# A change to a kernel

A Trainium2 kernel in Tile for eight cores. Each change is traced through the code before it is run; then its result is given, and at the end why.

## The inputs

From the reference program:

~~~python
D_MODEL = 1024
BATCH = 1
SEQ = 256
DEPTH = 2
GRID_W = 64
CTX_LEN = 256
MIX_WIDTH = 2 * D_MODEL
SSD_WIDTH = D_MODEL
SSD_HEAD_DIM = 64
SSD_HEADS = SSD_WIDTH // SSD_HEAD_DIM
SSD_GROUPS = 2
SSD_HPG = SSD_HEADS // SSD_GROUPS
SSD_STATE = 128
SSD_CHUNK = 128
CONV_K = 3
CONV_CH = SSD_WIDTH + 2 * SSD_GROUPS * SSD_STATE
GLA_HEADS = 4
GLA_V_WIDTH = MIX_WIDTH - SSD_WIDTH
GLA_K_WIDTH = GLA_V_WIDTH // 2
GLA_DK = GLA_K_WIDTH // GLA_HEADS
GLA_DV = GLA_V_WIDTH // GLA_HEADS
GLA_GATE_RANK = 16
GLA_GATE_NORM = 16.0
GLA_CHUNK = 64
D_FF = 4 * D_MODEL
EPS = 1e-6
IN_COLS = (2 * SSD_WIDTH + 2 * SSD_GROUPS * SSD_STATE + 2 * SSD_HEADS
           + 2 * GLA_K_WIDTH + 2 * GLA_V_WIDTH + 2 * GLA_GATE_RANK)
kernel_name = 'hybrid_ssd_gla_prefix_dit_block'
_drawn_inputs = setup_float32
def setup_float32(seed: int = 0) -> dict:
    key = jax.random.key(0)
    ks = jax.random.split(key, 24)
    D = D_MODEL
    f32 = jnp.float32
    def nrm(k, shape, scale):
        return jax.random.normal(k, shape, f32) * scale
    dt0 = jnp.exp(jax.random.uniform(ks[10], (DEPTH, 2, SSD_HEADS), f32)
                  * (math.log(0.1) - math.log(0.001)) + math.log(0.001))
    return {
        'x': nrm(ks[0], (BATCH, SEQ, D), 1.0),
        'c': nrm(ks[1], (BATCH, D), 1.0),
        'ctx': nrm(ks[2], (BATCH, CTX_LEN, D), 1.0),
        'c_ctx': nrm(ks[3], (D,), 1.0),
        'w_ada': nrm(ks[4], (DEPTH, D, 6 * D), 0.5 * D ** -0.5),
        'b_ada': nrm(ks[5], (DEPTH, 6 * D), 0.02),
        'norm1_g': 1.0 + nrm(ks[6], (DEPTH, D), 0.02),
        'w_in': nrm(ks[7], (DEPTH, D, IN_COLS), D ** -0.5),
        'conv_w': nrm(ks[8], (DEPTH, CONV_K, CONV_K, CONV_CH), 1.0 / CONV_K),
        'conv_b': nrm(ks[9], (DEPTH, CONV_CH), 0.02),
        'dt_bias': dt0 + jnp.log(-jnp.expm1(-dt0)),
        'a_log': jnp.log(jax.random.uniform(ks[11], (DEPTH, 2, SSD_HEADS), f32, minval=1.0, maxval=16.0)),
        'd_skip': 1.0 + nrm(ks[12], (DEPTH, 2, SSD_HEADS), 0.02),
        'ssd_norm_g': 1.0 + nrm(ks[13], (DEPTH, SSD_WIDTH), 0.02),
        'gla_w2': nrm(ks[14], (DEPTH, 2, GLA_GATE_RANK, GLA_K_WIDTH), GLA_GATE_RANK ** -0.5),
        'gla_b2': nrm(ks[15], (DEPTH, 2, GLA_K_WIDTH), 0.02),
        'gla_norm_g': 1.0 + nrm(ks[16], (DEPTH, GLA_DV), 0.02),
        'w_out': nrm(ks[17], (DEPTH, MIX_WIDTH, D), MIX_WIDTH ** -0.5),
        'norm2_g': 1.0 + nrm(ks[18], (DEPTH, D), 0.02),
        'w_ff1': nrm(ks[19], (DEPTH, D, D_FF), D ** -0.5),
        'w_ff2': nrm(ks[20], (DEPTH, D_FF, D), D_FF ** -0.5),
        'final_norm_g': 1.0 + nrm(ks[21], (D,), 0.02),
    }
def setup_float32(seed=0):
    import zlib
    import numpy as np
    out = dict(_drawn_inputs(seed))
    spreads = {}
    factors = {'norm1_g': 4.978,
     'conv_b': 26.261,
     'd_skip': 200.0,
     'ssd_norm_g': 52.018,
     'gla_b2': 8.0,
     'gla_norm_g': 26.95,
     'norm2_g': 12.348,
     'final_norm_g': 20.732}
    for name, (base, spread) in spreads.items():
        noise = np.random.default_rng([zlib.crc32(name.encode()), seed]).standard_normal(out[name].shape)
        drawn = base * np.exp(spread * noise) if base else spread * noise
        out[name] = __import__('jax').numpy.asarray(drawn.astype(out[name].dtype))
    for name, factor in factors.items():
        out[name] = (out[name] * factor).astype(out[name].dtype)
    return out
def setup_inputs():
    return {k: jnp.asarray(v).astype(jnp.bfloat16) for k, v in setup_float32(0).items()}
~~~

## The kernel

This version passes the check below. Parts that the changes do not touch are left out, as marked.

~~~python
import numpy as np
import ml_dtypes
from concourse import mybir
import concourse.bass as bass
BF = mybir.dt.bfloat16
F32 = mybir.dt.float32
U8 = mybir.dt.uint8
AF = mybir.ActivationFunctionType
OP = mybir.AluOpType
AX = mybir.AxisListType
G8 = [list(range(8))]
EPS = 1e-6
# ... lines 13 to 28 left out
def _consts():
# ... lines 30 to 44 left out
    cb = np.concatenate([ms.reshape(128, 128), rm, im] + [q.astype(np.float32) for q in sq], axis=1).astype(ml_dtypes.bfloat16)
# ... lines 46 to 51 left out
    return ca, cb, mg.reshape(128, 256)
class Eng:
    def __init__(self, eng, key, strict, pin):
        self.eng, self.key, self.strict, self.pin, self.last = eng, key, strict, pin, None
    def __getattr__(self, name):
        f = getattr(self.eng, name)
        def call(*a, **k):
            i = f(*a, **k)
            if self.key in self.strict and self.last is not None:
# ... lines 61 to 69 left out
def kernel(tc, ins, outs):
    nc = tc.nc
    P_ = nc.gpsimd
# ... lines 73 to 75 left out
        tc.add_manual_dep(a.ins, b.ins.name, NOSYNC, reason=why)
    strict = set()
    V, S_, T_ = Eng(nc.vector, "V", strict, after), Eng(nc.scalar, "S", strict, after), Eng(nc.tensor, "T", strict, after)
# ... lines 79 to 86 left out
    ca, cb, mg = _consts()
    d_ca = nc.inline_tensor(ca, name="own_ca")
    d_cb = nc.inline_tensor(cb, name="own_cb")
    d_mg = nc.inline_tensor(mg, name="own_mg")
    with tc.sbuf_pool(name="per", bufs=1) as per, tc.sbuf_pool(name="wk", bufs=2) as wk, \
# ... lines 92 to 96 left out
        def WT(shape, dt, name):
            nb = int(np.prod(shape[1:])) * (4 if dt == F32 else 2)
            if name.startswith(OWN):
                return wk.tile(shape, dt, name=name, tag=name, bufs=1)
            if nb <= 512:
                return wk.tile(shape, dt, name=name, tag=name, bufs=2)
            tag, b = ("k1", 6) if nb <= 1024 else ("k2", 4) if nb <= 2048 else ("k4", 2)
            tag += str(cur["s"])
            return wk.tile(shape, dt, name=name, tag=tag, bufs=b)
        def PS(name, dt=F32, small=False, shape=(128, 512), s=None):
            if "alt" in cur:
                cur["alt"] = s = 1 - cur["alt"]
            tag, b = ("ps0", 4) if small or (cur["s"] if s is None else s) == 0 else ("ps1", 4)
# ... lines 110 to 137 left out
        for dst, src in ((rows2[0:8, :], ins["final_norm_g"][:].rearrange("(k p) -> k p", p=128)),
# ... lines 139 to 141 left out
            P_.dma_start(out=dst, in_=src)
# ... lines 143 to 151 left out
        def load_ada(l, part, sel=None, held=None):
            lo, hi, tg = (0, 2048, "wadaA") if part == 0 else (2048, 6144, "wadaB")
            if (l, part) not in wada:
                wada[l, part] = PT([128, hi - lo], BF, tg)
            st = 1024 if l else 2048
            for n, c0 in enumerate(range(lo, hi, st)):
                if sel is not None and n not in sel:
                    continue
                i = paced(Y_.dma_start(out=wada[l, part][:, c0 - lo:c0 - lo + st], in_=ins["w_ada"][l, :, c0:c0 + st]))
# ... lines 161 to 165 left out
        P_.dma_start(out=rows1[0:96, :], in_=ins["b_ada"][:, :].rearrange("l (k p) -> (l k) p", p=128))
        P_.dma_start(out=rows1[96:112, :], in_=ins["norm1_g"][:, :].rearrange("l (k p) -> (l k) p", p=128))
        P_.dma_start(out=rows1[112:128, :], in_=ins["norm2_g"][:, :].rearrange("l (k p) -> (l k) p", p=128))
# ... lines 169 to 192 left out
        def load_win(l, names, held=None):
            src = ins["w_in"][l, :, :].rearrange("(k p) n -> p k n", p=128)
            for n in names:
# ... lines 196 to 204 left out
                else:
                    if n in ("B", "C"):
                        off = (pid // 4) * 128 + SEC[n]
                    elif n in ("q", "k"):
# ... lines 209 to 220 left out
        def load_wout(l, part=(0, 1), held=None):
            if len(wout) == l:
                wout.append([PT([128, 8, 1024], BF, f"wout{j}") for j in range(2)])
            for j in part:
# ... lines 225 to 294 left out
        def TA(out, in_, func, **kw):
            kind = KIND[func]
            if tab["kind"] != kind:
# ... lines 298 to 300 left out
                if tab["load"] is not None:
                    after(ld, tab["load"], "act table phase")
                tab.update(kind=kind, load=ld, ops=[])
            i = S_.activation(out=out, in_=in_, func=func, **kw)
# ... lines 305 to 313 left out
        strict.add("T")
# ... lines 315 to 317 left out
        V.tensor_scalar(out=cmx[:], in0=csr[:], scalar1=-80.0, scalar2=None, op0=OP.max)
        cex = PT([128, 2], F32, "cex")
        TA(out=cex[:], in_=cmx[:], func=AF.Exp, scale=-1.0)
# ... lines 321 to 323 left out
        TA(out=csg[:], in_=cln[:], func=AF.Exp, scale=-1.0)
        V.tensor_tensor(out=cs[:], in0=csr[:], in1=csg[:], op=OP.mult)
        def ada_mm(ps, off, l, part, behind=None):
            n = 16 if part == 0 else 32
            for t in range(n):
                i = mm(ps, ps[:, off + 2 * t:off + 2 * t + 2], wada[l, part][:, t * 128:(t + 1) * 128], cs[:], True, True)
                if behind is not None and t == 0:
# ... lines 331 to 336 left out
        V.scalar_tensor_tensor(out=xsq[:], in0=xt[:], scalar=1.0, in1=xt[:], op0=OP.mult, op1=OP.mult, accum_out=xss[:])
        xln = PT([64, 1], F32, "xln")
        TA(out=xln[:], in_=xss[:], func=AF.Ln, scale=1.0 / 1024, bias=epsd[0:64, :])
        xrs = PT([64, 1], F32, "xrs")
        TA(out=xrs[:], in_=xln[:], func=AF.Exp, scale=-0.5)
# ... lines 342 to 346 left out
        V.tensor_scalar(out=xh[:], in0=xt[:], scalar1=xrs[:], scalar2=None, op0=OP.mult)
# ... lines 348 to 370 left out
        def ada_ex(ps, n, key, mid=None, behind=None):
# ... lines 372 to 374 left out
            if behind is not None:
# ... lines 376 to 382 left out
            def fin(l, part, off, stage=None):
                c0, c1 = (0, 2) if part == 0 else (2, 6)
                w = (c1 - c0) * 16
                if stage in (None, 0):
                    V.tensor_reduce(out=sm[:, off:off + w], in_=g[:, :, off:off + w].rearrange("p r f -> p f r"), axis=AX.X, op=OP.add)
                if stage == 0:
                    return
                V.tensor_tensor(out=mod[l][:, c0:c1, :, :], in0=sm[:, off:off + w].rearrange("p (c k s) -> p c k s", c=c1 - c0, s=2),
                                in1=bc(p1[:, l * 48 + c0 * 8:l * 48 + c1 * 8].rearrange("p (c k) -> p c k", k=8), 3, 2), op=OP.add)
            return fin
        gsc = {}
        def mkG(l, which):
# ... lines 395 to 398 left out
            V.tensor_scalar(out=t1[:], in0=mod[l][:, ch, :, :], scalar1=1.0, scalar2=None, op0=OP.add)
# ... lines 400 to 405 left out
        for s in range(2):
            for k in range(8):
                sc, sh_ = gsc[0, 0][:, k, 1 - s:2 - s], mod[0][:, 0, k, 1 - s:2 - s]
                if k % 8 in (1, 4, 6):
                    S_.activation(out=ugn[s][:, k, :], in_=ugn[s][:, k, :], func=AF.Identity, scale=sc, bias=sh_)
                else:
                    iug = V.tensor_scalar(out=ugn[s][:, k, :], in0=ugn[s][:, k, :], scalar1=sc, scalar2=sh_, op0=OP.mult, op1=OP.add)
# ... lines 413 to 419 left out
        def mk_diag(l, behind=None, behind_s=None):
            diag[l] = PT([128, 3, 9, 128], BF, "diag")
            for tap in (4, 3, 5, 0, 1, 2, 6, 7, 8):
                for t in range(3):
                    c0 = t * 18 + l * 9 + tap
                    if (l == 0 and tap in (3, 4, 5)) or (l == 1 and t == 1):
                        i = S_.activation(out=diag[l][:, t, tap, :], in_=ident, func=AF.Identity, scale=p3[:, c0:c0 + 1])
                        if behind_s is not None:
                            after(i, behind_s, "fill")
                    else:
                        i = V.tensor_scalar(out=diag[l][:, t, tap, :], in0=ident, scalar1=p3[:, c0:c0 + 1], scalar2=None, op0=OP.mult)
                        if behind is not None:
# ... lines 432 to 439 left out
        V.tensor_scalar(out=nb2[:], in0=p2[:, 34:38], scalar1=-1.0, scalar2=None, op0=OP.mult)
        negm = PT([128, 2, 64], BF, "negm")
        i = V.tensor_scalar(out=negm[:], in0=msk, scalar1=-1.0, scalar2=1e30, op0=OP.add, op1=OP.mult)
        after(i, iug, "startup order")
        attms = [PT([128, 2, 2, 128], BF, f"attm{s}") for s in range(2)]
        for t in attms:
            P_.memset(t[:], 0.0)
        def rms_sq(s, eng="S"):
            cur["s"] = s
            sq = WT([128, 8, 32], BF, "nsq")
            if eng == "S":
                S_.activation(out=sq[:], in_=hres[s][:], func=AF.Square)
# ... lines 452 to 454 left out
        def rms_rs(sq):
# ... lines 456 to 461 left out
            TA(out=rs[:], in_=ln[:], func=AF.Exp, scale=-0.5)
            return rs
        def norm_hg(s, l, which, eng="S"):
            cur["s"] = s
            if eng == "V":
                sq = rms_sq(s, eng)
            hg = WT([128, 8, 32], F32, "nhg")
            V.tensor_tensor(out=hg[:], in0=hres[s][:], in1=bc(gsc[l, which][:, :, 1 - s], 2, 32), op=OP.mult)
            return sq if eng == "V" else rms_sq(s), hg
        def norm_mod(s, l, which, sqhg, warmup=0, split=False):
# ... lines 472 to 480 left out
            V.tensor_tensor(out=u[:].rearrange("p (k t) -> p k t", k=8), in0=h2[:], in1=bc(sh, 2, 32), op=OP.add)
# ... lines 482 to 490 left out
        def steps(gen, n=100):
            s0 = cur["s"]
            for _ in range(n):
                if next(gen, "end") == "end":
                    break
            cur["s"] = s0
# ... lines 497 to 501 left out
        class Conv:
# ... lines 503 to 507 left out
            def proj(a, n, eng, later=False):
# ... lines 509 to 512 left out
                copy = lambda: (S_.copy if eng == "S" else V.tensor_copy)(out=a.raw[:, t, :], in_=ps[:, 0:256])
                return copy if later else copy()
# ... lines 515 to 556 left out
        def phaseG(l, s, ug, g, mid=None):
# ... lines 558 to 570 left out
            V.tensor_tensor(out=dtr[:], in0=psd[:, 0:8].rearrange("p (m d h) -> p d m h", m=2, d=2),
                            in1=bc(pbr[:, 0, 4 * l:4 * l + 4].rearrange("p (d h) -> p d h", d=2), 2, 2), op=OP.add)
# ... lines 573 to 575 left out
            P_.tensor_tensor(out=mdt[:], in0=bc(msk, 2, 4), in1=bc(dt[:].rearrange("p d m h -> p d (m h)"), 3, 64), op=OP.mult)
            gab = WT([32, 256], BF, "gab")
            S_.copy(out=gab[:], in_=psg[0:32, 0:256])
# ... lines 579 to 585 left out
            for d in range(2):
                TA(out=la[:, d, :], in_=psl[:, d * 256:(d + 1) * 256], func=AF.Softplus, scale=-1.0,
# ... lines 588 to 592 left out
            V.tensor_tensor_scan(out=bcu[:, 0, :], data0=rm, data1=la[:, 0, :], initial=0.0, op0=OP.mult, op1=OP.add)
            yield
            cur["s"] = s
            V.tensor_tensor_scan(out=bcu[:, 1, ::-1], data0=rm, data1=la[:, 1, ::-1], initial=0.0, op0=OP.mult, op1=OP.add)
            g["bcu"] = bcu
        CS = {0: [0, 1, 2, 3], 1: [3, 2, 1, 0]}
        class Mix:
# ... lines 600 to 609 left out
            def kcopy(b):
                cur["s"] = b.s
                b.kt = WT([128, 256], BF, "kt")
                S_.copy(out=b.kt[:], in_=b.psk[:, 0:256])
# ... lines 614 to 618 left out
            def qcopy(b):
                cur["s"] = b.s
                b.qt = WT([128, 256], BF, "qt")
                S_.copy(out=b.qt[:], in_=b.psq[:, 0:256])
            def kq(b):
# ... lines 624 to 628 left out
                S_.copy(out=kqt[:].rearrange("p a t -> p (a t)"), in_=psk[:])
                b.kt, b.qt = kqt[:, 0, :], kqt[:, 1, :]
            def v(b, eng="S"):
# ... lines 632 to 638 left out
                (S_.copy if eng == "S" else V.tensor_copy)(out=b.vp[:], in_=psv[:, 0:256].rearrange("p (m n) -> p m n", m=2))
# ... lines 640 to 642 left out
            def cols1(b, R=True):
# ... lines 644 to 646 left out
                fl = lambda t: t[:].rearrange("p d m h -> p (d m h)")
# ... lines 648 to 651 left out
                V.tensor_copy(out=ahl[:, 0, :], in_=fl(adt))
                V.tensor_tensor(out=ahl[:, 1, :], in0=fl(adt), in1=ahl[:, 0, :], op=OP.subtract)
# ... lines 654 to 665 left out
                V.tensor_tensor(out=b.cc[:], in0=psc[:, 0:32], in1=cl[:], op=OP.add)
                b.dif = WT([128, 8], F32, "dif")
                V.tensor_tensor(out=b.dif[:], in0=b.cc[:, 8:16], in1=b.cc[:, 0:8], op=OP.subtract)
                if b.full:
# ... lines 670 to 673 left out
                    b.colsR(((0, V), (1, P_)) if R else ((1, P_),))
# ... lines 675 to 677 left out
            def cols2(b):
# ... lines 679 to 685 left out
                P_.tensor_tensor(out=b.dd[:].rearrange("p d (c i) -> p (d c) i", i=64),
                                 in0=bc(b.bl[:].rearrange("p d c -> p (d c)"), 2, 64),
                                 in1=b.bcu[:].rearrange("p d (c i) -> p (d c) i", i=64), op=OP.subtract)
            def diff(b, eng=None):
                cur["s"] = b.s
                psD = PS("psD")
                if eng == "V":
                    mm(psD, psD[:].rearrange("p (d a i) -> p d a i", d=2, a=4), ident, bc(negm[:], 2, 4), True, False)
                for x in (1, 0):
                    mm(psD, psD[:], sqf[:, 2, :], b.R[:, x, :, :].rearrange("p a i -> p (a i)"), x == 1 and eng != "V", x == 0 and eng is not None)
                if eng is not None:
# ... lines 697 to 701 left out
            def mcc(b):
                cur["s"] = b.s
                b.mc = WT([128, 2, 4, 64], F32, "mcc")
                P_.tensor_tensor(out=b.mc[:], in0=bc(b.cc[:, 0:8].rearrange("p (d a) -> p d a", d=2), 3, 64), in1=bc(negm[:], 2, 4),
                                 op=OP.subtract)
            def diff2(b):
                t = WT([128, 512], F32, "D")
                if b.l == 0:
                    V.tensor_tensor(out=t[:], in0=b.psD[:], in1=b.mc[:].rearrange("p d a i -> p (d a i)"), op=OP.subtract)
                    b.psD, b.clamped = t, True
                    return
                V.tensor_tensor(out=t[:].rearrange("p (a i) -> p a i", a=8), in0=b.psD[:].rearrange("p (a i) -> p a i", a=8),
                                in1=bc(b.cc[:, 0:8], 2, 64), op=OP.subtract)
                b.psD, b.clamped = t, True
            def exps(b):
                b.exps_a()
                b.exps_m()
            def exps_a(b):
                cur["s"] = b.s
                wst0 = WT([128, 8], F32, "wst0")
                TA(out=wst0[:], in_=b.dif[:], func=AF.Exp)
                b.dec = WT([128, 2, 2, 2, 2], F32, "dec")
                TA(out=b.dec[:].rearrange("p c d m h -> p (c d m h)"), in_=b.cc[:, 16:32], func=AF.Exp)
                if b.l == 0 or not b.full:
                    b.gdec_a()
                b.wst = WT([128, 8], F32, "wst")
                V.tensor_tensor(out=b.wst[:], in0=wst0[:], in1=b.dt[:].rearrange("p d m h -> p (d m h)"), op=OP.mult)
                b.wb = WT([128, 2, 4, 64], BF, "wb")
                P_.tensor_copy(out=b.wb[:].rearrange("p d a q -> p (d a) q"), in_=bc(b.wst[:], 2, 64))
                if b.full:
                    b.F = WT([128, 8], F32, "Fc")
                    TA(out=b.F[:], in_=b.cc[:, 0:8], func=AF.Exp)
                    if b.expmid:
                        b.expmid()
                    b.ki = WT([128, 2, 256], BF, "gei")
                    TA(out=b.ki[:], in_=b.bcu[:], func=AF.Exp, scale=1.0 / 16)
                b.ke = WT([128, 2, 256], BF, "gee")
                if not b.full:
                    TA(out=b.ke[:], in_=b.dd[:], func=AF.Exp, scale=-1.0 / 16)
                if b.full:
                    b.qd = WT([128, 2, 256], BF, "qd%d" % b.s)
                    TA(out=b.qd[:], in_=b.bcu[:], func=AF.Exp, scale=-1.0 / 16, bias=lnq[:])
                    if b.l == 1:
                        b.gdec_a()
                    TA(out=b.ke[:], in_=b.dd[:], func=AF.Exp, scale=-1.0 / 16)
                    b.M = WT([128, 2, 4, 64], BF, "em%d" % b.s)
                    if b.clamped:
                        TA(out=b.M[:].rearrange("p d a i -> p (d a i)"), in_=b.psD[:], func=AF.Exp)
                        return
                    b.D = WT([128, 8, 64], F32, "D")
                    S_.activation(out=b.D[:].rearrange("p a i -> p (a i)"), in_=b.psD[:], func=AF.Relu, scale=-1.0)
                    TA(out=b.M[:].rearrange("p d a i -> p (d a) i"), in_=b.D[:], func=AF.Exp, scale=-1.0)
            def gdec_a(b):
                b.gdec = WT([128, 2, 4], F32, "gdec")
                TA(out=b.gdec[:], in_=b.bl[:], func=AF.Exp, scale=-1.0 / 16)
            def exps_m(b, part=0, eng=None):
                if part in (0, 1):
                    V.tensor_tensor(out=b.ke[:], in0=bc(b.kt[:], 1, 2), in1=b.ke[:], op=OP.mult)
                if b.full and part in (0, 4):
                    (eng or V).tensor_tensor(out=b.ki[:], in0=bc(b.kt[:], 1, 2), in1=b.ki[:], op=OP.mult)
                if b.full and part in (0, 2):
                    (eng or V).tensor_tensor(out=b.qd[:], in0=bc(b.qt[:], 1, 2), in1=b.qd[:], op=OP.mult)
                if b.full and part in (0, 3):
                    (eng or V).tensor_tensor(out=b.M[:], in0=b.M[:], in1=b.mdt[:], op=OP.mult)
            def gstates(b, eng="S"):
                cur["s"] = b.s
                pskt = PS("pskt", BF)
                for d in range(2):
                    for m in range(2):
                        T_.transpose(pskt[:, (d * 2 + m) * 128:(d * 2 + m + 1) * 128], b.ke[:, d, m * 128:(m + 1) * 128], ident)
                keT = WT([128, 2, 2, 128], BF, "keT")
                (S_.copy if eng == "S" else V.tensor_copy)(out=keT[:].rearrange("p d m n -> p (d m n)"), in_=pskt[:])
                b.keT = keT
            def gupd(b):
                cur["s"] = b.s
                keT = b.keT
                b.psu = [PS("psu%d" % c2) for c2 in range(2)]
                for c2 in range(2):
                    sl = slice(64 * c2, 64 * c2 + 64)
                    for d in range(2):
                        for m in range(2):
                            mm(b.psu[c2], b.psu[c2][:, (2 * d + m) * 128:(2 * d + m + 1) * 128], keT[sl, d, m, :], b.vp[sl, m, :],
                               True, True)
            def grec(b, part=0):
                cur["s"] = b.s
                if part != 2:
                    b.gHc, b.gentry, b.gfin = {}, {0: {}, 1: {}}, {}
                    for d in range(2):
                        b.gHc[d], b.gentry[d][CS[d][0]] = b.prev.gfin[d] if b.prev else (None, None)
                for i in range(b.nst) if part == 0 else range(1) if part == 1 else range(1, b.nst):
                    for d in range(2):
                        c = CS[d][i]
                        last = b.s == 0 and i == 3
                        H = b.gHc[d]
                        u = b.psu[c % 2][:, (2 * d + c // 2) * 128:(2 * d + c // 2 + 1) * 128]
                        Hn = WT([128, 128], F32, "S%d%d" % (d, last))
                        if H is None:
                            V.tensor_copy(out=Hn[:], in_=u)
                        else:
                            V.scalar_tensor_tensor(out=Hn[:], in0=H, scalar=b.gdec[:, d, c:c + 1], in1=u,
                                                   op0=OP.mult, op1=OP.add)
                        b.gHc[d] = Hn[:]
                        if not (b.full or last):
                            continue
                        Hb = WT([128, 128], BF, "Sb%d%d%d" % (d, i, b.s))
                        b.pool = P_.tensor_copy(out=Hb[:], in_=Hn[:])
                        if i + 1 < 4:
                            b.gentry[d][CS[d][i + 1]] = Hb
                        if last:
                            b.gfin[d] = (Hn[:], Hb)
            def gatt(b, s=None):
                cur["s"] = b.s
                psat = PS("psat", s=s)
                for d in range(2):
                    for m in range(2):
                        sl = slice(m * 128, (m + 1) * 128)
                        mm(psat, psat[:, (d * 2 + m) * 128:(d * 2 + m + 1) * 128], b.ki[:, d, sl], b.qd[:, d, sl], True, True)
                b.attm = attms[b.s]
                V.copy_predicated(out=b.attm[:], mask=bc(mgl, 2, 2), data=psat[:].rearrange("p (d m i) -> p d m i", d=2, m=2))
            def tok(b, eng="S", xw=True):
                cur["s"] = b.s
                act = b.A.act
                psx = PS("psxb", BF)
                for t in range(2):
                    for m in range(2):
                        T_.transpose(psx[:, (2 * t + m) * 128:(2 * t + m + 1) * 128], act[:, t, m * 128:(m + 1) * 128], ident)
                b.psx = psx
                if eng:
                    b.tokc(eng)
                if xw:
                    b.tokw()
            def tokc(b, eng):
                cur["s"] = b.s
                b.xb = WT([128, 2, 2, 128], BF, "xb")
                (S_.copy if eng == "S" else V.tensor_copy)(out=b.xb[:].rearrange("p a m n -> p (a m n)"), in_=b.psx[:])
            def tokw(b):
                b.xw = WT([128, 2, 4, 64], BF, "xw")
                V.tensor_tensor(out=b.xw[:].rearrange("p d a q -> p d (a q)"), in0=bc(b.xb[:, 0, :, :].rearrange("p m n -> p (m n)"), 1, 2),
                                in1=b.wb[:].rearrange("p d a q -> p d (a q)"), op=OP.mult)
            def cb(b, eng=None):
                cur["s"] = b.s
                act = b.A.act
                pscb = PS("pscb")
                for c2 in range(2):
                    sl = slice(64 * c2, 64 * c2 + 64)
                    for m in range(2):
                        c = 2 * m + c2
                        mm(pscb, pscb[sl, m * 64:(m + 1) * 64], act[:, 1, c * 64:(c + 1) * 64], act[:, 2, c * 64:(c + 1) * 64], True, True)
                cbs = WT([128, 2, 2, 64], BF, "cbs")
                S_.copy(out=cbs[:], in_=bc(pscb[:, 0:128].rearrange("p (m i) -> p m i", m=2), 2, 2))
                (eng or V).tensor_tensor(out=b.M[:].rearrange("p d a i -> p d (a i)"), in0=b.M[:].rearrange("p d a i -> p d (a i)"),
                                in1=bc(cbs[:].rearrange("p m h i -> p (m h i)"), 1, 2), op=OP.mult)
            def states(b):
                cur["s"] = b.s
                b.pss = [PS("psst%d" % c2) for c2 in range(2)]
                for c2 in range(2):
                    sl = slice(64 * c2, 64 * c2 + 64)
                    for d in range(2):
                        for m in range(2):
                            if 2 * m + c2 in CS[d][:b.nst]:
                                mm(b.pss[c2], b.pss[c2][:, (2 * d + m) * 128:(2 * d + m + 1) * 128], b.xb[sl, 1, m, :],
                                   b.xw[sl, d, 2 * m:2 * m + 2, :].rearrange("p h q -> p (h q)"), True, True)
            def rec(b):
                cur["s"] = b.s
                Hc, b.entry, b.fin = {}, {0: {}, 1: {}}, {}
                for d in range(2):
                    Hc[d], b.entry[d][CS[d][0]] = b.prev.fin[d] if b.prev else (None, zst)
                for i in range(b.nst):
                    for d in range(2):
                        c = CS[d][i]
                        H = Hc[d]
                        last = b.s == 0 and i == 3
                        u = b.pss[c % 2][:, (2 * d + c // 2) * 128:(2 * d + c // 2 + 1) * 128]
                        Hn = WT([128, 128], F32, "H%d%d" % (d, last))
                        if H is None:
                            V.tensor_copy(out=Hn[:], in_=u)
                        else:
                            for h in range(2):
                                hs = slice(64 * h, 64 * h + 64)
                                V.scalar_tensor_tensor(out=Hn[:, hs], in0=H[:, hs], scalar=b.dec[:, c % 2, d, c // 2, h:h + 1],
                                                       in1=u[:, hs], op0=OP.mult, op1=OP.add)
                        Hc[d] = Hn[:]
                        if not (b.full or last):
                            continue
                        Hb = WT([128, 128], BF, "Hb%d%d%d" % (d, i, b.s))
                        b.pool = P_.tensor_copy(out=Hb[:], in_=Hn[:])
                        if i + 1 < 4:
                            b.entry[d][CS[d][i + 1]] = Hb
                        if last:
                            b.fin[d] = (Hn[:], Hb)
            def yo(b, s=None):
                cur["s"] = b.s
                CT = b.A.act[:, 2, :]
                b.psyo = PS("psyo", s=s)
                yo = b.psyo[:].rearrange("p (d m n) -> p d m n", d=2, m=2)
                for c2 in range(2):
                    sl = slice(64 * c2, 64 * c2 + 64)
                    for d in range(2):
                        for m in range(2):
                            c = 2 * m + c2
                            mm(b.psyo, yo[sl, d, m, :], CT[:, c * 64:(c + 1) * 64], b.entry[d][c][:], True, True)
                b.tt = WT([128, 2, 2, 128], BF, "yt")
                V.tensor_tensor(out=b.tt[:].rearrange("p d m (h q) -> p (d m h) q", h=2),
                                in0=b.psyo[:].rearrange("p (a q) -> p a q", a=8), in1=bc(b.F[:], 2, 64), op=OP.mult)
            def y0(b):
                cur["s"] = b.s
                xsT = b.A.act[:, 0, :]
                b.psy = [PS("psy%d" % c2) for c2 in range(2)]
                for c2 in range(2):
                    mm(b.psy[c2], b.psy[c2][:, 0:128].rearrange("p (m i) -> p m i", m=2), dskd[b.l][:],
                       xsT.rearrange("p (m c i) -> p m c i", m=2, c=2)[:, :, c2, :], True, False)
                for c2 in range(2):
                    sl = slice(64 * c2, 64 * c2 + 64)
                    for h in range(2):
                        hs = slice(64 * h, 64 * h + 64)
                        for m in range(2):
                            for d in range(2):
                                mm(b.psy[c2], b.psy[c2][hs, m * 64:(m + 1) * 64], b.xb[sl, 0, m, hs], b.M[sl, d, 2 * m + h, :], False, False)
            def y1(b):
                cur["s"] = b.s
                for c2 in range(2):
                    sl = slice(64 * c2, 64 * c2 + 64)
                    for m in range(2):
                        for d in range(2):
                            if b.entry[d][2 * m + c2] is not zst:
                                mm(b.psy[c2], b.psy[c2][:, m * 64:(m + 1) * 64], b.tt[sl, d, m, :], ident[sl, sl], False, False)
                pay = b.A.pay
                for c2 in range(2):
                    zv = pay[:, :, 0, :].rearrange("p (m c e) t -> p m c e t", m=2, c=2)[:, :, c2, :, :]
                    V.tensor_tensor(out=zv, in0=b.psy[c2][:, 0:128].rearrange("p (m e t) -> p m e t", m=2, e=2), in1=zv, op=OP.mult)
            def o(b, eng="S"):
                cur["s"] = b.s
                pay = b.A.pay
                pso = PS("pso")
                first = True
# ... lines 937 to 940 left out
                inter = [(d, c) for d in range(2) for c in CS[d] if b.gentry[d].get(c) is not None]
                for n_, (d, c) in enumerate(inter):
                    mm(pso, pso[:, c * 64:(c + 1) * 64], b.gentry[d][c][:], b.qd[:, d, c * 64:(c + 1) * 64], False, n_ == len(inter) - 1)
                (S_.copy if eng == "S" else V.tensor_copy)(out=pay[:, :, 1, :], in_=pso[:, 0:256].rearrange("p (r t) -> p r t", r=8))
# ... lines 945 to 949 left out
        def outproj(l, s, rec, eng="S"):
# ... lines 951 to 953 left out
            S_.activation(out=ysq[:], in_=rec[:, :, 0:2, :], func=AF.Square)
# ... lines 955 to 957 left out
            W = P_ if eng == "V" else V
# ... lines 959 to 984 left out
            TA(out=rs[:], in_=lns[:], func=AF.Exp, scale=-0.5)
# ... lines 986 to 1003 left out
            V.tensor_tensor(out=tb[:], in0=ta[:, 0, :, :], in1=ta[:, 1, :, :], op=OP.add)
            V.tensor_tensor(out=tb[:], in0=tb[:], in1=gate, op=OP.mult)
            V.tensor_tensor(out=tb[:], in0=tb[:], in1=hres[s][:], op=OP.add)
# ... lines 1007 to 1016 left out
            V.tensor_tensor(out=hres[s][:], in0=tb[:], in1=tmp[:], op=OP.add)
        class Ffn:
# ... lines 1019 to 1026 left out
            def up(f, ct, ks=range(8)):
# ... lines 1028 to 1032 left out
                if ks[-1] == 7:
                    if f.rsg is not None:
# ... lines 1035 to 1038 left out
                        S_.activation(out=rl[:], in_=t[:], func=AF.Relu, bias=f.cvec[:, ct:ct + 1])
# ... lines 1040 to 1042 left out
                    S_.activation(out=rl[:], in_=f.pf[ct][:, 0:256], func=AF.Relu)
# ... lines 1044 to 1049 left out
            def down(f, c2, ks=range(4)):
                cur["s"] = f.s
                if f.snds is None:
                    f.snds = [WT([128, 8, 32 * n], BF, "fsnd%d" % q) for q, n in enumerate(f.nct)]
                    f.svs = [t[:].rearrange("p r (c t) -> p c r t", t=32) for t in f.snds]
                two = f.split and c2 == 3
                if ks[0] == 0:
                    f.pq[c2] = [PS("psf2")] * 2 if not two else [PS("psf2"), PS("psf2")]
                for ci in range(2):
                    ct, b = 2 * c2 + ci, f.pq[c2][ci]
                    for k in ks:
                        mm(b, b[:, ci * 256:(ci + 1) * 256], wf2[f.l][:, k, ct * 128:(ct + 1) * 128], f.hid[:, k, :],
                           (two or ci == 0) and k == 0, (two or ci == 1) and k == 3)
                if ks[-1] == 3:
                    for ci in range(2):
                        ct, b = 2 * c2 + ci, f.pq[c2][ci]
                        o = f.svs[max(0, c2 - 1) if f.split else 0][:, ct if not f.split or ct < 4 else ci, :, :]
                        i_ = b[:, ci * 256:(ci + 1) * 256].rearrange("p (r t) -> p r t", r=8)
                        g_ = mod[f.l][:, 5, ct, 1 - f.s:2 - f.s]
                        if (ci if f.split and c2 > 1 else c2) % 2 == 0:
                            f.last = S_.activation(out=o, in_=i_, func=AF.Copy, scale=g_)
                        else:
                            f.last = V.tensor_scalar(out=o, in0=i_, scalar1=g_, scalar2=None, op0=OP.mult)
# ... lines 1073 to 1079 left out
            def fin(f):
# ... lines 1081 to 1086 left out
                V.tensor_tensor(out=hres[f.s][:], in0=ps[:, 0:256].rearrange("p (k t) -> p k t", k=8), in1=hres[f.s][:], op=OP.add)
        ug = ugn
        nid = PT([128, 128], BF, "nid")
        i = V.tensor_scalar(out=nid[:], in0=ident, scalar1=-1.0, scalar2=None, op0=OP.mult)
        after(i, iug, "startup order")
        zst = PT([128, 128], BF, "zst")
        V.memset(zst[:], 0.0)
        dsum = PT([128, 2], F32, "dsum")
        ids = V.tensor_tensor(out=dsum[:], in0=pb[:, :, 0], in1=pb[:, :, 1], op=OP.add)
        after(ids, iug, "startup order")
        for l in range(2):
            mk_dskd(l)
        G0 = [{}, {}]
        gG = [phaseG(0, s, ug[s], G0[s]) for s in range(2)]
        a0, a1 = [Conv(0, s, ug[s]) for s in range(2)]
        b0 = Mix(0, 0, ug[0], a0, G0[0], True)
        b1 = Mix(0, 1, ug[1], a1, G0[1], True, b0)
        strict.update("TY")
        pace["n"] = 3
        load_wout(0)
        steps(gG[0], 1)
        steps(gG[1], 1)
        steps(gG[0], 1)
        steps(gG[1], 1)
        b0.kq()
        steps(gG[0])
        steps(gG[1])
        b0.v()
        b0.cols()
        b1.cols()
        b1.kq()
        b1.v()
        a0.proj("xs", "S")
        b0.mcc()
        b0.diff("P")
        b0.diff2()
        a0.proj("B", "S")
        b1.mcc()
        b1.diff("P")
        b1.diff2()
        a0.proj("C", "S")
        b0.exps()
        b1.exps()
        b0.gstates()
        a1.proj("xs", "S")
        b0.gupd()
        b0.gatt()
        b0.grec()
        a0.conv("xs")
        a0.silu("xs")
        a1.proj("B", "S")
        for n in ("B", "C"):
            a0.conv(n)
            a0.silu(n)
        b0.tok()
        b0.cb()
        a0.zr()
        b0.states()
        b0.rec()
        a1.proj("C", "S")
        psa = PS("psada", small=True)
        ada_mm(psa, 0, 0, 1)
        ada0 = ada_ex(psa, 64, "b", behind=b0.pool)
        a1.conv("xs")
        a1.silu("xs")
        a1.conv("B")
        a1.silu("B")
        b0.y0()
        b0.yo()
        strict.update("VS")
        b1.gstates()
        a1.conv("C")
        a1.silu("C")
        ada0(0, 1, 0, 0)
        b0.y1()
        b1.tok()
        b0.o()
        b0.send()
        pace["n"] = 0
        load_ada(1, 0, None, S_.last)
        load_f1(0, S_.last)
        load_ada(1, 1, (0, 1), S_.last)
        win_alloc(1)
        b1.gupd()
        b1.cb(P_)
        b1.states()
        ada0(0, 1, 0, 1)
        b1.grec(1)
        mkG(0, 1)
        a1.zr(0, act=False)
        b1.rec()
        g0 = outproj(0, 0, b0.got, "V")
        steps(g0, 1)
        a1.zact()
        b1.gatt(0)
        b1.y0()
        b1.yo(0)
        steps(g0, 1)
        b1.grec(2)
        steps(g0, 3)
        b1.y1()
        steps(g0, 4)
        steps(g0, 2)
        b1.o()
        b1.send()
        load_ada(1, 1, (2, 3), S_.last)
        load_f2(0, S_.last)
        steps(g0, 9)
        warm(2)
        g1 = outproj(0, 1, b1.got, "V")
        steps(g1, 2)
        psa = PS("psada", small=True)
        ada_mm(psa, 0, 1, 0)
        steps(g0)
        sh = norm_hg(0, 0, 1, "V")
        steps(g1, 1)
        u2c = norm_mod(0, 0, 1, sh)
        steps(g1, 8)
        warm(2)
        ada_mm(psa, 32, 1, 1)
        ada1 = ada_ex(psa, 96, "c", behind=b1.pool)
        warm(1)
        steps(g1)
        sh = norm_hg(1, 0, 1)
        fc = Ffn(0, 0, u2c)
        fc.up(0)
        fc.up(1)
        fl = Ffn(0, 1, norm_mod(1, 0, 1, sh))
        pace["n"] = 0
        load_win(1, ("dt", "ga", "k"), V.last)
        fc.up(2)
        fc.up(3)
        dg = mk_diag(1)
        fc.down(0, range(3))
        fc.down(1, range(3))
        fc.down(0, range(3, 4))
        fc.down(1, range(3, 4))
        steps(dg, 2)
        fc.down(2)
        steps(dg, 1)
        fc.down(3)
        fc.send()
        load_win(1, ("v", "xs", "B"), fc.last)
        ada1(1, 0, 0)
        mkG(1, 0)
        ada1(1, 1, 32)
        mkG(1, 1)
        for ct in range(3):
            fl.up(ct)
        fc.fin()
        sh = norm_hg(0, 1, 0)
        fl.up(3)
        ugc = norm_mod(0, 1, 0, sh)
        load_win(1, ("q",), V.last)
        for c2 in range(4):
            fl.down(c2)
            steps(dg, 1 + c2 % 2)
        fl.send()
        load_win(1, ("C", "z"), fl.last)
        steps(dg)
        Gc, Gl = {}, {}
        cur["alt"] = 0
        aC, gC = Conv(1, 0, ugc), phaseG(1, 0, ugc, Gc)
        bC = Mix(1, 0, ugc, aC, Gc, False)
        steps(gC, 1)
        bC.k()
        steps(gC, 1)
        bC.kcopy()
        bC.cols1()
        steps(gC, 1)
        fl.fin()
        sh = norm_hg(1, 1, 0, "V")
        steps(gC)
        bC.cols2()
        bC.v("S")
        ugl = norm_mod(1, 1, 0, sh)
        pace["n"] = 3
        load_win(1, ("r",), V.last)
        load_wout(1)
        load_f1(1)
        aC.proj("xs", "V")
        aC.proj("B", "V")
        bC.exps()
        aC.conv("xs")
        aC.conv("B")
        bC.gstates("V")
        aC.silu("xs")
        aC.silu("B")
        aL, gL = Conv(1, 1, ugl), phaseG(1, 1, ugl, Gl, lambda: bC.tok(None, xw=False))
        bL = Mix(1, 1, ugl, aL, Gl, True, bC)
        bL.colmid = lambda: bC.tokc("V")
        bL.expmid = bL.kcopy
        warm(1)
        bC.gupd()
        steps(gL, 1)
        bC.grec(1)
        bL.k(range(4))
        steps(gL, 1)
        bC.grec(2)
        bL.cols1(False)
        bL.k(range(4, 8))
        steps(gL)
        bL.cols2()
        bL.colsR()
        aL.proj("xs", "V")
        bC.tokw()
        cp = aL.proj("B", "V", True)
        bL.diff("V")
        bL.diff2()
        cp()
        bL.exps_a()
        bL.exps_m(1)
        bL.exps_m(3, P_)
        bL.exps_m(4, P_)
        bC.states()
        bC.rec()
        aL.conv("xs")
        aL.conv("B")
        aL.silu("xs")
        aL.silu("B")
        bL.v("S")
        bL.tok()
        bL.gstates("S")
        aL.proj("C", "V")
        bL.states()
        bL.gupd()
        aL.conv("C")
        aL.silu("C")
        bL.rec()
        bL.q()
        bL.qcopy()
        bL.grec(1)
        bL.exps_m(2)
        bL.cb()
        bL.yo()
        aL.one("z")
        bL.grec(2)
        bL.gatt()
# ... lines 1325 to 1330 left out
        V.tensor_copy(out=shl[:, :, 0], in_=sh_)
        V.tensor_tensor(out=shl[:, :, 1], in0=sh_, in1=shl[:, :, 0], op=OP.subtract)
# ... lines 1333 to 1336 left out
        steps(outproj(1, 1, bL.got))
# ... lines 1338 to 1345 left out
        V.tensor_tensor(out=u[:].rearrange("p (k t) -> p k t", k=8), in0=hres[1][:], in1=bc(gsc[1, 1][:, :, 0], 2, 32), op=OP.mult)
# ... lines 1347 to 1350 left out
        V.tensor_copy(out=cv0[:], in_=psv[:, 0:8:2])
        cvec = PT([128, 4], F32, "cvec")
        V.tensor_tensor(out=cvec[:], in0=psv[:, 1:8:2], in1=cv0[:], op=OP.add)
# ... lines 1354 to 1364 left out
        for k in range(4):
            for c2 in range(2):
                f.down(c2, range(k, k + 1))
        f.down(2)
        f.down(3)
# ... lines 1370 to 1373 left out
        S_.activation(out=sq[:], in_=hres[1][:], func=AF.Square)
        hg = WT([128, 8, 32], BF, "nhg")
        V.tensor_tensor(out=hg[:], in0=hres[1][:], in1=bc(p2[:, 0:8], 2, 32), op=OP.mult)
# ... lines 1377 to 1388 left out
        TA(out=rsf[:], in_=lnf[:], func=AF.Exp, scale=-0.5)
        fo = PT([128, 256], BF, "fo")
        V.tensor_scalar(out=fo[:], in0=pso[:, 0:256], scalar1=rsf[:], scalar2=None, op0=OP.mult)
# ... lines 1392 to 1400 left out
~~~

## The check

Each version is built for the chip and then run in the instruction-level simulator with its race detector on. The run must end, and the outputs must be finite and agree with the reference within bounds. A version can fail by a data race, a semaphore race, a deadlock, NaN or inf, wrong values, a read of memory that it has not written, or a refusal by the build. The simulator fills memory that was never written with NaN and refuses most reads of bytes that still belong to an earlier tile. Tile gives a tile its slot at its first write; tiles of one tag take their slots in the order in which the code first writes them, while other ready work may be reordered; a deadlock over slots is found when the kernel is built. The race detector takes semaphore waits and drains, with what follows from them, as order. Queue order serves between TensorE's matmuls and transposes, except in the row-tile case below; on another engine it does not order a compute instruction's write after an earlier compute instruction's read, whatever the distance. It also counts as data races, when nothing orders them, two engines on one PSUM bank and 32-partition quadrant, reads included; two matmuls from different row tiles of one tiling mode into one bank and quadrant; and two Pool instructions in which different Q7 cores both read or both write the same 16 partitions, the cores being counted from each operand's start partition. A wait on an engine's compute instruction covers its earlier compute instructions. Most reads of SBUF or PSUM bytes last written under another tensor's name are refused, padding included.

## Change 1, to the kernel above

~~~diff
--- before.py
+++ after.py
@@ -782,7 +782,7 @@
                         for m in range(2):
                             mm(b.psu[c2], b.psu[c2][:, (2 * d + m) * 128:(2 * d + m + 1) * 128], keT[sl, d, m, :], b.vp[sl, m, :],
                                True, True)
-            def grec(b, part=0):
+            def grec(b, part=0, eng=None):
                 cur["s"] = b.s
                 if part != 2:
                     b.gHc, b.gentry, b.gfin = {}, {0: {}, 1: {}}, {}
@@ -797,6 +797,10 @@
                         Hn = WT([128, 128], F32, "S%d%d" % (d, last))
                         if H is None:
                             V.tensor_copy(out=Hn[:], in_=u)
+                        elif eng is not None:
+                            hd = WT([128, 128], F32, "Sd%d" % d)
+                            S_.activation(out=hd[:], in_=H, func=AF.Copy, scale=b.gdec[:, d, c:c + 1])
+                            eng.tensor_tensor(out=Hn[:], in0=hd[:], in1=u, op=OP.add)
                         else:
                             V.scalar_tensor_tensor(out=Hn[:], in0=H, scalar=b.gdec[:, d, c:c + 1], in1=u,
                                                    op0=OP.mult, op1=OP.add)
@@ -838,7 +842,7 @@
                 b.xw = WT([128, 2, 4, 64], BF, "xw")
                 V.tensor_tensor(out=b.xw[:].rearrange("p d a q -> p d (a q)"), in0=bc(b.xb[:, 0, :, :].rearrange("p m n -> p (m n)"), 1, 2),
                                 in1=b.wb[:].rearrange("p d a q -> p d (a q)"), op=OP.mult)
-            def cb(b, eng=None):
+            def cb(b, eng=None, later=False):
                 cur["s"] = b.s
                 act = b.A.act
                 pscb = PS("pscb")
@@ -849,8 +853,9 @@
                         mm(pscb, pscb[sl, m * 64:(m + 1) * 64], act[:, 1, c * 64:(c + 1) * 64], act[:, 2, c * 64:(c + 1) * 64], True, True)
                 cbs = WT([128, 2, 2, 64], BF, "cbs")
                 S_.copy(out=cbs[:], in_=bc(pscb[:, 0:128].rearrange("p (m i) -> p m i", m=2), 2, 2))
-                (eng or V).tensor_tensor(out=b.M[:].rearrange("p d a i -> p d (a i)"), in0=b.M[:].rearrange("p d a i -> p d (a i)"),
+                f = lambda: (eng or V).tensor_tensor(out=b.M[:].rearrange("p d a i -> p d (a i)"), in0=b.M[:].rearrange("p d a i -> p d (a i)"),
                                 in1=bc(cbs[:].rearrange("p m h i -> p (m h i)"), 1, 2), op=OP.mult)
+                return f if later else f()
             def states(b):
                 cur["s"] = b.s
                 b.pss = [PS("psst%d" % c2) for c2 in range(2)]
@@ -1168,13 +1173,14 @@
         load_ada(1, 1, (0, 1), S_.last)
         win_alloc(1)
         b1.gupd()
-        b1.cb(P_)
+        cbm = b1.cb(None, True)
         b1.states()
         ada0(0, 1, 0, 1)
-        b1.grec(1)
+        b1.grec(0, P_)
         mkG(0, 1)
         a1.zr(0, act=False)
         b1.rec()
+        cbm()
         g0 = outproj(0, 0, b0.got, "V")
         steps(g0, 1)
         a1.zact()
@@ -1182,7 +1188,6 @@
         b1.y0()
         b1.yo(0)
         steps(g0, 1)
-        b1.grec(2)
         steps(g0, 3)
         b1.y1()
         steps(g0, 4)
~~~

### Trace

1. Hunks in diff order.
 - `grec` gains `eng=None`; nothing is allocated by the signature.
 - The recurrence loop gains a middle arm. It makes a tile `hd` [128,128] F32 named `"Sd%d" % d`, has ScalarE write `H * gdec` into it, and has `eng` add `hd` and `u` into `Hn`.
 - `cb` gains `later=False`.
 - The multiply of `b.M` by `cbs` becomes a lambda `f`, either returned or called.
 - The call `b1.cb(P_)` becomes `cbm = b1.cb(None, True)`, moving that multiply from Pool to VectorE and to a later place.
 - `b1.grec(1)` becomes `b1.grec(0, P_)`.
 - `cbm()` is added after `b1.rec()`.
 - `b1.grec(2)` is removed.

2. The new signature and its callers. The other printed calls are `b0.grec()`, `bC.grec(1)`, `bC.grec(2)`, `bL.grec(1)` and `bL.grec(2)`. Each leaves `eng` at None, so the test `elif eng is not None` is false for them and they fall to the old `V.tensor_copy` or `V.scalar_tensor_tensor`. Only the `b1` call changes behaviour.

3. Is the new arm reached for `b1`? `b1 = Mix(0, 1, ug[1], a1, G0[1], True, b0)` gives layer 0, s = 1, and by position the previous mixer is `b0`. With part = 0, `part != 2` holds, so `b.gHc[d], b.gentry[d][CS[d][0]] = b.prev.gfin[d]`. For `b0`, `last = b.s == 0 and i == 3` is true in the fourth trip, which sets `b.gfin[d] = (Hn[:], Hb)`. `b0.grec()` ran with part 0. The line that sets `nst` is left out, but the changed line reads `b.prev.gfin[d]` as the old `b1.grec(1)` did, so that key exists. Hence `H` is an access pattern, not None, and the first arm is skipped. The second arm is taken from the first trip.

4. The loop by hand, with `CS[0] = [0,1,2,3]` and `CS[1] = [3,2,1,0]`.
 - First trip, i = 0, d = 0: c = 0, `u = b.psu[0][:, 0:128]`, `hd` tag "Sd0", `Hn` tag "S00".
 - i = 0, d = 1: c = 3, `u = b.psu[1][:, 384:512]`, since (2·1 + 1)·128 = 384.
 - Last trip, i = 2, d = 0: c = 2, `u = b.psu[0][:, 128:256]`.
 - Last trip, i = 2, d = 1: c = 1, `u = b.psu[1][:, 256:384]`.
 All column ranges fit the 512 fp32 columns of one bank and match the ranges that `gupd` fills with `(2 * d + m) * 128`, where c = 2m + c2. The indices are right.

5. ScalarE operand check. `S_.activation(out=hd[:], in_=H, func=AF.Copy, scale=b.gdec[:, d, c:c + 1])` reads SBUF fp32, takes a [128,1] pointer scale and writes SBUF fp32. `AF.Copy` with a pointer scale also stands in `Ffn.down`. `b.gdec` is [128, 2, 4] F32 and is written by `gdec_a` inside `b1.exps()` before this, since `b.l == 0` holds. That operand set is in order.

6. Is the Pool add legal? The line is `eng.tensor_tensor(out=Hn[:], in0=hd[:], in1=u, op=OP.add)`. At the call `eng` is `P_`, and `P_ = nc.gpsimd`. `Hn` and `hd` come from `WT`, so they are SBUF tiles. `u` is a slice of `b.psu[c % 2]`, and `b.psu = [PS("psu%d" % c2) for c2 in range(2)]`. The matmuls in `gupd` write `b.psu[c2]` through `mm`. TensorE writes only PSUM, so these tiles lie in PSUM, whatever the omitted tail of `PS` contains. The new line therefore gives a GpSimd instruction a PSUM source.

7. What the chip says of that operand. The Trainium skill's page on PSUM states that GpSimd can neither read nor write PSUM, and that any such instruction fails the back end's verifier with "GPSIMD Instructions cannot access PSUM". Does anything divert the instruction? `P_` is the bare `nc.gpsimd`, not an `Eng` wrapper and not `nc.any`, so the engine is fixed by the call and no routing can move the add to VectorE. The earlier Pool work in this file keeps to SBUF: the `P_.tensor_copy` into `Hb` reads `Hn`, and `b.mc`, `b.dd` and `b.wb` are made from SBUF tiles. The old arm used `V` for `u`, which has a PSUM read path. The refusal comes with the instruction of the very first trip and does not depend on the schedule.

8. The deferred multiply. `cbm` captures `b`, `eng` = None and `cbs`. When called it issues `V.tensor_tensor` on `b.M` [128,2,4,64] BF and a broadcast of `cbs`, all SBUF. `cbs` is 256 bf16 = 512 bytes, so `nb <= 512` gives it its own tag with two slots. Between the `cb` and `cbm()` no other printed call makes a `cbs`. The next reader of `b.M` is `b1.y0()`, which comes after `cbm()` in code, so the dependency tracking sees the write first. `b0.cb()` and `bL.cb()` take `later=False` and call `f()` at once.

9. PSUM slots with the new order. For s = 1 the tag is "ps1" with four slots. `b1` asks for psu0, psu1, pscb, psst0, psst1 in that order; `pscb` is freed by the ScalarE copy in `cb`, which is not deferred, so the fifth has a way to a slot. Reading all of psu inside one `grec(0)` frees those two earlier than the removed `grec(2)` did. No new cycle shows in the printed lines.

10. The removed `b1.grec(2)`. It ran trips 1 to nst−1; part 0 covers all of `range(b.nst)`, so `gentry` is still complete before `b1.o()`. The `Hb` tags "Sb%d%d%d" carry i and s, so the trips do not press on each other. No explicit wait goes with the removed line.

11. Space. "Sd0" and "Sd1" add 512 bytes times two slots each, 2 KiB per partition, unless `OWN` catches the name. The total cannot be formed from the printed lines, and the growth is small.

12. Weighing. Data flow, indices and order of the change hold up. The one certain fault is the Pool `tensor_tensor` whose `in1` is a PSUM slice, reached in trip i = 0, d = 0 of `b1.grec(0, P_)`. It precedes any run, so races or values cannot be met first. The forecast is a refusal by the build over GpSimd touching PSUM.

Verdict before the run: the build refuses it (chance of passing: 3 in 100).

### Result

The version was refused by the build.

~~~text
ValueError: I-1089 (InstTensorTensor): ins[1], tensor 'psu0_1060', is in PSUM, which the Pool engine (nc.gpsimd) cannot read or write, and the compiler refuses it. Issue this instruction on nc.vector or nc.scalar, or give it a tensor in SBUF
~~~

## Trying a fix

Steps 6 and 7 found this fault: 'psu0_1060' is `u`, the slice of `b.psu[0]` in trip i = 0, d = 0, and ins[1] is `in1=u` of the Pool add. A repair that keeps the add on Pool must bring `u` into SBUF first; ScalarE can, straight into `Hn`.

~~~diff
--- before.py
+++ after.py
@@ -801,5 +801,6 @@
                             hd = WT([128, 128], F32, "Sd%d" % d)
                             S_.activation(out=hd[:], in_=H, func=AF.Copy, scale=b.gdec[:, d, c:c + 1])
-                            eng.tensor_tensor(out=Hn[:], in0=hd[:], in1=u, op=OP.add)
+                            S_.copy(out=Hn[:], in_=u)
+                            eng.tensor_tensor(out=Hn[:], in0=hd[:], in1=Hn[:], op=OP.add)
                         else:
                             V.scalar_tensor_tensor(out=Hn[:], in0=H, scalar=b.gdec[:, d, c:c + 1], in1=u,
~~~

ScalarE reads PSUM, and the Pool add then has three SBUF operands of equal layout, so the refusal goes. The add in place reads and writes the same elements, and the copy needs no new tile. The six copies free both psu banks before `b1.rec()`. What remains is the change's own risk: up to 2 KiB for "Sd0" and "Sd1", and the longer ScalarE order among left-out lines. No slot cycle shows, so a pass is likely. Chance of passing: 82 in 100.

The patched version was refused by the build.

~~~text
ValueError: Not enough space for pool "wk" with 97.9375 kb per partition, max_allocated=0 in MemoryType.SB. There was 96.125 kb per partition left
Pool allocated at kernel.py:91
~~~

### A second try, on top of the first

The first fault is gone: the build no longer names a Pool operand in PSUM, and a second fault that it hid now shows. Pool "wk" needs 97.9375 kb, and 96.125 kb are left, 1.8125 kb short. The line `hd = WT([128, 128], F32, "Sd%d" % d)` set it off. Its 512 bytes miss the `nb <= 512` bound of sharing, so "Sd0" and "Sd1" likely take two slots each, 2 kb in all. Without them 95.9375 kb fit, with 0.1875 kb over, too little for even one such slot. A repair has to hold the scaled state in bytes that exist. `H` itself serves: its bf16 copy `Hb` is already made, `b.gHc[d]` moves on to `Hn`, and `b0.gfin[d]` passes its fp32 tile only to `b1`. A shared "k1" slot would instead contend with longer-lived tiles.

~~~diff
--- before.py
+++ after.py
@@ -799,8 +799,7 @@
                             V.tensor_copy(out=Hn[:], in_=u)
                         elif eng is not None:
-                            hd = WT([128, 128], F32, "Sd%d" % d)
-                            S_.activation(out=hd[:], in_=H, func=AF.Copy, scale=b.gdec[:, d, c:c + 1])
+                            S_.activation(out=H, in_=H, func=AF.Copy, scale=b.gdec[:, d, c:c + 1])
                             S_.copy(out=Hn[:], in_=u)
-                            eng.tensor_tensor(out=Hn[:], in0=hd[:], in1=Hn[:], op=OP.add)
+                            eng.tensor_tensor(out=Hn[:], in0=H, in1=Hn[:], op=OP.add)
                         else:
                             V.scalar_tensor_tensor(out=Hn[:], in0=H, scalar=b.gdec[:, d, c:c + 1], in1=u,
~~~

Without `hd` the pool falls to 95.9375 kb, below 96.125. The scale in place waits for the Pool copy into `Hb`, a tracked write after read, and every later reader wants the scaled state. "S00" and "S10" hold `H` and `Hn` in two slots as before. The remaining risk is the longer ScalarE order and a left-out reader of `gfin`; both seem small. Chance of passing: 86 in 100.

The patched version passed the check.

The passing run confirms that the build accepts SBUF operands for the add, that "wk" fits, and that the check finds no race or wrong value; the patched version was not run on a chip. The patch cures both faults. It gives up scaling while Pool copies `H` into `Hb`, and adds six ScalarE copies. "miss the `nb <= 512` bound" is false: 512 meets it and so gets a tag of its own. That "S00" and "S10" hold `H` and `Hn` is true only from the second trip on: in the first, `H` is the last state of `b0`, in "S01" or "S11". Passing `V` as `eng` would need no copy, but that is untried.

## Why change 1 failed

The deciding rule stands on the Trainium skill's PSUM page: GpSimd can neither read nor write PSUM. It is a static refusal, independent of the schedule. Before the change `V.scalar_tensor_tensor` read `u`, which VectorE may do, and Pool only copied `Hn` to `Hb` within SBUF. The second rule is one of space: a name that `WT` gives a tag of its own costs its bytes times its slots in "wk", whatever room the rest leaves. The old line needed no tile between `H` and `Hn`.

On a chip. The build refuses this version, so no program exists and nothing reaches a chip.

The trace in hindsight. The forecast was right about the refusal. Steps 6 and 7 decided it, by following `P_` to `nc.gpsimd` and `u` to the `psu` tiles. Step 11 put the growth at 2 KiB and left the total open; the next run showed that this did not fit, so the Pool operand was not the change's one fault. Step 3 rested partly on the left-out line that sets `nst`, which does not bear on the result. The patched version keeps the PSUM order of step 9 and the deferred multiply of step 8, with the copies as the readers of `psu`, and its pass found no fault in either.

To carry over. When a change hands an existing operation to GpSimd through an engine parameter, trace every operand back to its pool: one that a matmul wrote lies in PSUM, and the build refuses it. Weigh each new tile tag against the room left, too: a small growth can overflow a nearly full pool.
